# A change to a kernel

A Trainium2 kernel in Tile. Each change is traced through the code before it is run; then its result is given, and at the end why.

## The inputs

From the reference program:

~~~python
D_MODEL = 1024
BATCH = 1
SEQ = 1024
DEPTH = 1
GRID_W = 64
CTX_LEN = 256
MLSTM_HEADS = 4
MLSTM_DH = 128
MLSTM_W = MLSTM_HEADS * MLSTM_DH
MLSTM_CHUNK = 64
QK_CONV = 3
N_GATES = 4 * MLSTM_HEADS
ATTN_HEADS = 8
KV_HEADS = 2
ATTN_DH = 64
ATTN_W = ATTN_HEADS * ATTN_DH
KV_W = KV_HEADS * ATTN_DH
GQA_GROUP = ATTN_HEADS // KV_HEADS
WINDOW = 128
ATTN_BLOCK = 128
ROPE_BASE = 10000.0
ROPE_AXIS_PAIRS = ATTN_DH // 4
MIX_W = MLSTM_W + ATTN_W
IN_SPLITS = (2 * MLSTM_W, 3 * MLSTM_W, 4 * MLSTM_W, 4 * MLSTM_W + N_GATES,
             4 * MLSTM_W + N_GATES + ATTN_W, 4 * MLSTM_W + N_GATES + ATTN_W + KV_W)
IN_COLS = 4 * MLSTM_W + N_GATES + ATTN_W + 2 * KV_W
D_FF = 2816
FFN_CONV = 3
EPS = 1e-6
kernel_name = 'hymba_mlstm_swa_convglu_dit'
_drawn_inputs = setup_inputs
def setup_inputs(seed: int = 0) -> dict:
    key = jax.random.key(seed)
    ks = jax.random.split(key, 20)
    nrm = lambda k, shape, s: jax.random.normal(k, shape, jnp.float32) * s
    f_bias = jnp.linspace(3.0, 6.0, MLSTM_HEADS, dtype=jnp.float32)
    zero_h = jnp.zeros((MLSTM_HEADS,), jnp.float32)
    gate_base = jnp.stack([zero_h, f_bias, zero_h, f_bias]).reshape(-1)
    return {
        'x': nrm(ks[0], (BATCH, SEQ, D_MODEL), 1.0),
        'c': nrm(ks[1], (BATCH, D_MODEL), 1.0),
        'ctx': nrm(ks[2], (BATCH, CTX_LEN, D_MODEL), 1.0),
        'c_ctx': nrm(ks[3], (D_MODEL,), 1.0),
        'w_ada': nrm(ks[4], (DEPTH, D_MODEL, 6 * D_MODEL), 0.5 * D_MODEL ** -0.5),
        'b_ada': nrm(ks[5], (DEPTH, 6 * D_MODEL), 0.02),
        'norm_mix': 1.0 + nrm(ks[6], (DEPTH, D_MODEL), 0.02),
        'norm_ffn': 1.0 + nrm(ks[7], (DEPTH, D_MODEL), 0.02),
        'w_in': nrm(ks[8], (DEPTH, D_MODEL, IN_COLS), D_MODEL ** -0.5),
        'gate_b': gate_base[None, :] + nrm(ks[9], (DEPTH, N_GATES), 0.1),
        'qk_conv_w': nrm(ks[10], (DEPTH, QK_CONV, 2 * MLSTM_W), QK_CONV ** -0.5),
        'qk_conv_b': nrm(ks[11], (DEPTH, 2 * MLSTM_W), 0.02),
        'mlstm_norm': 1.0 + nrm(ks[12], (DEPTH, MLSTM_W), 0.02),
        'attn_sink': nrm(ks[13], (DEPTH, ATTN_HEADS), 0.5),
        'w_out': nrm(ks[14], (DEPTH, MIX_W, D_MODEL), MIX_W ** -0.5),
        'w_up': nrm(ks[15], (DEPTH, D_MODEL, 2 * D_FF), D_MODEL ** -0.5),
        'ffn_conv_w': nrm(ks[16], (DEPTH, FFN_CONV, D_FF), FFN_CONV ** -0.5),
        'ffn_conv_b': nrm(ks[17], (DEPTH, D_FF), 0.02),
        'w_down': nrm(ks[18], (DEPTH, D_FF, D_MODEL), D_FF ** -0.5),
        'final_norm': 1.0 + nrm(ks[19], (D_MODEL,), 0.02),
    }
def setup_inputs(seed=0):
    import zlib
    import numpy as np
    out = dict(_drawn_inputs(seed))
    spreads = {}
    factors = {'ctx': 3.172,
     'norm_mix': 8.0,
     'norm_ffn': 8.0,
     'qk_conv_b': 173.944,
     'mlstm_norm': 32.398,
     'attn_sink': 8.0,
     'ffn_conv_b': 23.414,
     'final_norm': 22.655}
    for name, (base, spread) in spreads.items():
        noise = np.random.default_rng([zlib.crc32(name.encode()), seed]).standard_normal(out[name].shape)
        drawn = base * np.exp(spread * noise) if base else spread * noise
        out[name] = jnp.asarray(drawn.astype(out[name].dtype))
    for name, factor in factors.items():
        out[name] = (out[name] * factor).astype(out[name].dtype)
    return out
~~~

## The kernel

This version passes the check below. Parts that the changes do not touch are left out, as marked.

~~~python
import collections
from contextlib import ExitStack
import numpy as np
import concourse.bass as bass
import concourse.tile as tile
from concourse import mybir
F32 = mybir.dt.float32
F32R = mybir.dt.float32r
BF16 = mybir.dt.bfloat16
AF = mybir.ActivationFunctionType
ALU = mybir.AluOpType
AX = mybir.AxisListType
PSUM = bass.MemoryType.PSUM
DRAM = bass.MemoryType.DRAM
P = 128
D = 1024
KT = D // P
SEQ = 1024
# ... lines 19 to 28 left out
NF = FF // P
# ... lines 30 to 32 left out
XW = 272
# ... lines 34 to 69 left out
def build(tc, I, out, dbg=None):
    nc = tc.nc
    dbg = dbg or {}
    V, S, G, T = nc.vector, nc.scalar, nc.gpsimd, nc.tensor
# ... lines 74 to 115 left out
    def hsl(part, kt, c):
        if c < NC:
            return hc[part][:, kt, c * P:(c + 1) * P]
        c -= NC
        return hl[c // 4][part][:, kt, c % 4 * P:(c % 4 + 1) * P]
    st = p1.enter_context(tc.tile_pool(name="st", bufs=2))
    def load_split(src, w, rawf=None, split=True, alloc=True, now=range(2)):
        room = lambda: [st.tile([P, KT, XW], F32R, name=n, tag=n)[:].rearrange("p a b -> p (a b)")[:, :KT * w]
                        .rearrange("p (k f) -> p k f", k=KT) for n in ("wh", "wl")]
        hi, lo = room() if alloc else (None, None)
# ... lines 126 to 129 left out
        def cut(q):
            ks, raw = slice(4 * q, 4 * q + 4), raws[q]
            S.copy(hi[:, ks, :w], raw[:, :, :w])
            V.tensor_tensor(out=lo[:, ks, :w], in0=raw[:, :, :w], in1=hi[:, ks, :w].bitcast(F32), op=ALU.subtract)
        if split:
# ... lines 135 to 137 left out
            return hi, lo
        for q in now:
            load(q)
        def rest(qs=range(2)):
            nonlocal hi, lo
            if hi is None:
                hi, lo = room()
            for q in qs:
                cut(q)
            return hi, lo
# ... lines 148 to 151 left out
    pk = pkk.enter_context(tc.tile_pool(name="pk", bufs=1, space=PSUM))
# ... lines 153 to 172 left out
    V.tensor_scalar(out=spc("qkc", 0, 32), in0=spc("qkc", 0, 32), scalar1=0.5, scalar2=None, op0=ALU.mult)
# ... lines 174 to 176 left out
    V.tensor_reduce(out=sel[:], in_=ident[:].rearrange("p (g v) -> p v g", g=4)[:, 0:2], axis=AX.X, op=ALU.add)
    S.activation(spc("c4", 0, 4 * KT), spc("c4", 0, 4 * KT), AF.Silu)
    V.tensor_reduce(out=spc("c", 0, 4), in_=ident[:].rearrange("p (q v) -> p q v", q=4), axis=AX.X, op=ALU.add)
# ... lines 180 to 189 left out
        V.tensor_scalar(out=xi[:], in0=xi[:], scalar1=rstd[:, c:c + 1], scalar2=None, op0=ALU.mult)
# ... lines 191 to 204 left out
    def ada_load(n, q, cut=1):
        if n == 3:
            wt = st.tile([P, KT, XW], F32R, name="wt", tag=("wh", "wl")[q])
            wa = wt[:].rearrange("p a b -> p (a b)")[:, 0:2048].bitcast(F32).rearrange("p (k f) -> p k f", k=4)
# ... lines 209 to 218 left out
    def ada_mm(n, q):
        if q == 0:
            if n in (0, 1):
                pas[-1] = pk.tile([P, SEQ], F32, name="pa", tag="pp")
# ... lines 223 to 229 left out
    def ada_vec(n):
# ... lines 231 to 234 left out
        k4 = slice(4 * half, 4 * half + 4)
        V.tensor_tensor(out=dst[:, k4], in0=pm[:, 0:8].rearrange("p (j c) -> p j c", j=4),
                        in1=bc(spc(("bsh_a", "bsc_a")[n // 2], 4 * half, 4), 2), op=ALU.add)
# ... lines 238 to 241 left out
    def modulate(half, grp, ks=range(4)):
        t0, w, j, dst = ((0, 256, 1, hc), (256, 512, 0, hl[0]), (768, 512, 0, hl[-1]))[grp]
        hhs = {}
        kts = [4 * half + k for k in ks]
        kts.sort(key=lambda kt: kt % 4 not in MV[grp])
        for kt in kts:
            hhs[kt] = ym[:, 3 + hn[0] % HB, :w]
            hn[0] += 1
            eng = V if kt % 4 in MV[grp] else G
            eng.tensor_scalar(out=hhs[kt], in0=xT[:, kt, t0:t0 + w], scalar1=modG[:, kt, j:j + 1],
                              scalar2=modS[:, kt, j:j + 1], op0=ALU.mult, op1=ALU.add)
        for kt in kts:
# ... lines 254 to 257 left out
    def mm3(ps, st_hi, st_lo, mv_hi, mv_lo, first, last):
        T.matmul(ps, st_hi, mv_hi, start=first, stop=False)
        T.matmul(ps, st_hi, mv_lo, start=False, stop=False)
        T.matmul(ps, st_lo, mv_hi, start=False, stop=last)
# ... lines 262 to 268 left out
        V.tensor_tensor(out=sv(dst), in0=sv(dst), in1=sv(ta[:])[:, :, ::-1], op=ALU.add)
    def px_mm(c, kts):
# ... lines 271 to 277 left out
        for kt in kts:
# ... lines 279 to 281 left out
        V.tensor_tensor(out=gates[:, c, :], in0=px[:, 0:16], in1=rwc("gate_b"), op=ALU.add)
# ... lines 283 to 383 left out
        V.tensor_scalar(out=rwc("gain"), in0=rwc("gain"), scalar1=0.5, scalar2=None, op0=ALU.mult)
# ... lines 385 to 416 left out
        V.scalar_tensor_tensor(out=fl(e_), in0=fl(z), scalar=-1.0, in1=fl(z), op0=ALU.mult, op1=ALU.min)
        S.activation(fl(e_), fl(e_), AF.Exp)
        V.tensor_scalar(out=fl(u_), in0=fl(e_), scalar1=2.0, scalar2=None, op0=ALU.add)
        V.reciprocal(fl(u_), fl(u_))
        V.tensor_tensor(out=fl(e_), in0=fl(e_), in1=fl(u_), op=ALU.mult)
        V.tensor_tensor(out=fl(u_), in0=fl(e_), in1=fl(e_), op=ALU.mult)
        V.tensor_scalar(out=fl(pz), in0=fl(u_), scalar1=1.0 / 15, scalar2=None, op0=ALU.mult)
        for k in (13, 11, 9, 7, 5, 3):
            V.scalar_tensor_tensor(out=fl(pz), in0=fl(pz), scalar=1.0 / k, in1=fl(u_), op0=ALU.add, op1=ALU.mult)
        V.scalar_tensor_tensor(out=fl(pz), in0=fl(pz), scalar=1.0, in1=fl(e_), op0=ALU.add, op1=ALU.mult)
        V.tensor_scalar(out=fl(z), in0=fl(z), scalar1=0.0, scalar2=None, op0=ALU.min)
        V.scalar_tensor_tensor(out=fl(lf), in0=fl(pz), scalar=-2.0, in1=fl(z), op0=ALU.mult, op1=ALU.add)
# ... lines 429 to 435 left out
        V.tensor_tensor(out=fl(a_), in0=fl(li), in1=fl(cum), op=ALU.subtract)
# ... lines 437 to 443 left out
        V.tensor_scalar(out=dg[:, 0], in0=ident[:40, :40], scalar1=cm[:, 0, P - 1:P], scalar2=None, op0=ALU.mult)
        V.tensor_scalar(out=dg[:, 1], in0=ident[:40, :40], scalar1=cm[:, 1, 0:1], scalar2=None, op0=ALU.mult)
# ... lines 446 to 458 left out
        V.tensor_tensor(out=fl(M_), in0=fl(m0), in1=fl(cmx), op=ALU.max)
        V.tensor_tensor(out=fl(gi), in0=fl(m0), in1=fl(M_), op=ALU.subtract)
        S.activation(fl(gi), fl(gi), AF.Exp)
        V.scalar_tensor_tensor(out=fl(gfl), in0=fl(cum), scalar=-1.0, in1=fl(M_), op0=ALU.mult, op1=ALU.subtract)
        V.tensor_scalar(out=fl(gfl), in0=fl(gfl), scalar1=88.0, scalar2=None, op0=ALU.min)
        S.activation(fl(gfl), fl(gfl), AF.Exp)
        V.tensor_tensor(out=fl(gw), in0=fl(a_), in1=fl(me), op=ALU.subtract)
        S.activation(fl(gw), fl(gw), AF.Exp)
        V.tensor_scalar(out=fl(gw), in0=fl(gw), scalar1=float(DH) ** -0.5, scalar2=None, op0=ALU.mult)
        V.tensor_tensor(out=fl(gd), in0=fl(m0), in1=fl(me), op=ALU.subtract)
# ... lines 469 to 477 left out
    def conv_silu(dst, ps, w, cb):
        return [lambda: S.activation(dst, ps[:, :w], AF.Identity, bias=spc("qkc", cb + 3), scale=spc("qkc", cb + 1)),
                None,
                lambda: V.scalar_tensor_tensor(out=dst[:, 1:w], in0=ps[:, 0:w - 1], scalar=spc("qkc", cb),
                                               in1=dst[:, 1:w], op0=ALU.mult, op1=ALU.add),
                lambda: V.scalar_tensor_tensor(out=dst[:, 0:w - 1], in0=ps[:, 1:w], scalar=spc("qkc", cb + 2),
                                               in1=dst[:, 0:w - 1], op0=ALU.mult, op1=ALU.add),
                None,
                lambda: S.activation(ps[:, :w], dst, AF.Tanh),
                None,
                lambda: V.scalar_tensor_tensor(out=dst, in0=ps[:, :w], scalar=1.0, in1=dst, op0=ALU.add, op1=ALU.mult)]
# ... lines 489 to 491 left out
    def dense(h, wkq, wvo, kT, qT, va):
# ... lines 493 to 498 left out
        def kq(which):
            pp = pk.tile([P, SEQ], F32, name="pp", tag="pp")
            pc_ = pd.tile([P, 512], F32, name="pc_", tag="d") if which == 0 else None
            cs = slice(which * P, which * P + P)
            cb = (which * H + h) * 4
            parts = ((0, 0), (1, 0), (0, 1))
            if which == 0:
                for kt in range(KT):
                    for (sw, part) in parts:
                        T.matmul(pc_[:, :CTX], wkq[sw][:, kt, cs], hc[part][:, kt, :], start=kt == 0 and sw + part == 0,
                                 stop=kt == KT - 1 and part == 1)
# ... lines 510 to 512 left out
            for kt in range(KT):
                for (sw, part) in parts:
                    for n in range(2):
                        T.matmul(pp[:, 512 * n:512 * n + 512], wkq[sw][:, kt, cs],
                                 hl[n][part][:, kt, :], start=kt == 0 and sw + part == 0, stop=kt == KT - 1 and part == 1)
                yield work(1.28)
            todo.extend(conv_silu(kT[:, CTX:] if which == 0 else qT[:], pp, SEQ, cb))
# ... lines 520 to 532 left out
        for kt in range(KT):
# ... lines 534 to 558 left out
    def mlstm(h, kT, qT, va):
# ... lines 560 to 624 left out
        def step(c, ps):
            T.matmul(ps, kwf[:, c], va[:, c], start=True, stop=True)
            nx = tp.tile([P, E1], F32, name="cst", tag="cst")
            if cf[0] is None:
                V.tensor_copy(nx[:], ps)
            else:
                V.scalar_tensor_tensor(out=nx[:], in0=cf[0], scalar=g1(gd, 0, c), in1=ps, op0=ALU.mult, op1=ALU.add)
            cf[0] = nx[:]
            cfs.append(nx[:])
        def first(c):
# ... lines 635 to 675 left out
        first(NC)
        tail = None
        yield
        for c in range(NC, NCH):
            if c + 1 < NCH:
                first(c + 1)
# ... lines 682 to 711 left out
        tiles = {}
# ... lines 713 to 745 left out
    def kprep(c):
# ... lines 747 to 754 left out
        hi, lo = (kT2[i][:, :, c * P:(c + 1) * P] for i in range(2))
        S.copy(hi, pv)
        V.tensor_tensor(out=lo, in0=pv, in1=hi.bitcast(F32), op=ALU.subtract)
    def qproj(i, b):
        px = pd.tile([P, 512], F32, name="px", tag="d")
        for kt in range(KT):
# ... lines 761 to 764 left out
        if i == 0:
            zs.append(pq.tile([P, 2, 2 * P], F32, name="z", tag="p_", bufs=PB, padded_shape=[P, 2, 321]))
# ... lines 767 to 771 left out
        V.scalar_tensor_tensor(out=qs[:, :, 1], in0=qh, scalar=float(ADH) ** -0.5, in1=qs[:, :, 0].bitcast(F32),
                               op0=ALU.mult, op1=ALU.subtract)
# ... lines 774 to 780 left out
    def load_wo(kt, room, eng, halves=False):
# ... lines 782 to 784 left out
        hi, lo = room()
        wos.append((hi, lo))
        for cs in (slice(0, 512), slice(512, D)) if halves else (slice(0, D),):
# ... lines 788 to 791 left out
            V.tensor_tensor(out=lo[:, cs], in0=raw[:, cs], in1=hi[:, cs].bitcast(F32), op=ALU.subtract)
# ... lines 793 to 807 left out
        V.tensor_tensor(out=vl, in0=rv, in1=vh.bitcast(F32), op=ALU.subtract)
# ... lines 809 to 856 left out
    for h in range(H):
# ... lines 858 to 860 left out
        else:
            wq = [wkq]
            late = lambda: wq.append(load_split(I["w_q"][1], 256, lambda: pq.tile([P, 4, 256], F32, name="wr", tag="rga")))
# ... lines 864 to 873 left out
            pq = rstk.enter_context(tc.tile_pool(name="pq", bufs=1, side="right"))
# ... lines 875 to 877 left out
        with tc.manual_schedule(engines=order_):
            dn = dense(h + 1, wkq, wvo, *nh) if nh else qgen()
            rate = RATE if nh else RATE3
            for n, _ in enumerate(mlstm(h, *cur)):
                if nh is None and n == LW3:
                    late()
# ... lines 884 to 933 left out
    class Wout:
# ... lines 935 to 951 left out
        def lo(self):
            r = lambda a: a[:].rearrange("p (j q) -> p j q", j=4)
            V.tensor_tensor(out=r(self.l), in0=self.src, in1=r(self.h).bitcast(F32), op=ALU.subtract)
        def mm(self, n, kt):
            if kt == 0:
                self.po = pO.tile([P, 512], F32, name="po", tag="o")
            ns, js = slice(512 * n, 512 * n + 512), slice(kt * P, kt * P + P)
            w = wos[self.k0 + kt]
            mm3(self.po[:], self.h[:, js], self.l[:, js], w[0][:, ns], w[1][:, ns], kt == 0, kt == 3)
        def add(self, n):
            ns = slice(512 * n, 512 * n + 512)
# ... lines 963 to 965 left out
    class Pair:
# ... lines 967 to 979 left out
        def S(self, j):
# ... lines 981 to 985 left out
            bs = slice(CTX + self.lb * P, CTX + (self.hb + 1) * P)
# ... lines 987 to 997 left out
        def ex(self, j):
            self.p[j] = pq.tile([P, 642], F32, name="p_", tag="p_", bufs=PB)
            S.activation(self.p[j][:, :self.nk + 1], self.sv[j], AF.Exp, bias=self.nm[:, j:j + 1], scale=1.0,
                         accum_out=self.ss[:, j:j + 1])
        def nrm(self):
            V.reciprocal(self.ss[:], self.ss[:])
            for j in range(2):
                w = slice(0, self.nk)
                G.tensor_scalar(out=self.p[j][:, w], in0=self.p[j][:, w], scalar1=self.ss[:, j:j + 1],
# ... lines 1007 to 1022 left out
        def lo(self, i):
            w = len(self.kr(i)) * 2 * P
            if w:
                self.pl[i] = pq.tile([P, 512], F32R, name="pl_", tag="QTo", bufs=3)
                V.tensor_tensor(out=self.pl[i][:, :w], in0=self.pt[i][:, :w], in1=self.ph[i][:, :w].bitcast(F32),
                                op=ALU.subtract)
        def pv(self, i):
            if i == 0:
                self.u = pU.tile([P, 2 * P], F32, name="u", tag="u")
            last = self.nkb - 1
            for m, part in enumerate((self.ph, self.pl)):
                for kk, kb in enumerate(self.kr(i)):
                    c = kb if kb < NC else self.lb + kb
                    T.matmul(self.u[:], vv[:, c, self.g], part[i][:, kk * 2 * P:(kk + 1) * 2 * P],
                             start=kb + m == 0, stop=kb == last and m == 1)
# ... lines 1038 to 1047 left out
    pSs = [(pk, "pp")]
    null = type("N", (), {"__getattr__": lambda s, n: (lambda *a: None)})()
    live = {}
# ... lines 1051 to 1056 left out
    def token(w, t):
        more[t, 1] += [w.load, w.tr]
        more[t, 2] += [w.hi]
        more[t + 1, 3] += [w.lo]
# ... lines 1061 to 1082 left out
    more[n - 3, 2] += [f0.hi, f0.lo]
# ... lines 1084 to 1087 left out
    live[0] = Pair(*pairs[0])
    live[0].sk(0)
    w0.load()
    for t in range(n + 2):
        blk, sub = divmod(t, 4)
        if sub == 0 and blk + 1 < NL:
            lq = load_q(blk + 1)
        if t in WOT:
            k = 4 + WOT.index(t)
            room = [wop.tile([P, D], F32R, name=f"wo{n}{k}")[:] for n in "hl"]
            with tc.issue_after(lq):
                wogs.append(load_wo(k, lambda room=room: room, G, True))
# ... lines 1100 to 1102 left out
        N, A, B, C, E = (live.get(t + 1 - i, null) for i in range(5))
        A.S(0)
        E.lo(2)
# ... lines 1106 to 1108 left out
        if t == 0:
# ... lines 1110 to 1112 left out
            pSs.append((pa_.enter_context(tc.tile_pool(name="pS", bufs=1, space=PSUM, side="right")), "s"))
# ... lines 1114 to 1116 left out
            w0.lo()
# ... lines 1118 to 1125 left out
        C.lo(0)
# ... lines 1127 to 1138 left out
        C.lo(1)
# ... lines 1140 to 1146 left out
    E.lo(2)
# ... lines 1148 to 1162 left out
    hbp = rst2.enter_context(tc.tile_pool(name="hbp", bufs=1, side="right", reuse_waits="tile"))
    hB = [hbp.tile([P, 7, 4, 512], F32R, name=f"hB{i}") for i in range(2)]
    tbk = ExitStack()
    tbp = tbk.enter_context(tc.tile_pool(name="tbp", bufs=1, side="right", reuse_waits="tile"))
    B11, B21, B22, T1, T2, T3, T4 = range(7)
    def split2(hi, lo, src):
        S.copy(hi, src)
        V.tensor_tensor(out=lo, in0=src, in1=hi.bitcast(F32), op=ALU.subtract)
    er = eW.tile([P, 2, 512], F32, name="er")
    e0 = [eW.tile([P, 2, 512], F32R, name=f"e0{n}") for n in "hl"]
    nc.sync.dma_start(er[:], I["w_up"][0, :, 0:2].rearrange("p q k f -> p q (k f)"))
    split2(e0[0][:], e0[1][:], er[:])
    flat = lambda a: a[:].rearrange("p a b -> p (a b)")
    pu = ExitStack()
    pA = pu.enter_context(tc.tile_pool(name="pA", bufs=2, space=PSUM, reuse_waits="tile"))
    pTk = ExitStack()
    pT = pTk.enter_context(tc.tile_pool(name="pT2", bufs=4, space=PSUM, side="right", reuse_waits="tile"))
    pOk = ExitStack()
    pO = pOk.enter_context(tc.tile_pool(name="pO2", bufs=2, space=PSUM, reuse_waits="tile"))
    ys, hns, rs, pts, raws, tbs = ({} for _ in range(6))
    sub = lambda e, o, x, y: e.tensor_tensor(out=o, in0=x, in1=y, op=ALU.subtract)
    yslice = lambda b: yTa[:, :, b * P:(b + 1) * P]
    def ysplit_h(b, eng=G):
        ys[b] = [t4.tile([P, 4, P], F32R, name=f"y{n}", tag=f"y{n}", bufs=3 if n == "h" else 2) for n in "hl"]
        eng.copy(ys[b][0][:], yslice(b)) if eng is S else eng.tensor_copy(ys[b][0][:], yslice(b))
    def ysplit_l(b):
        sub(V, ys[b][1][:], yslice(b), ys[b][0][:].bitcast(F32))
    def load_x(b):
        xs[b] = t3.tile([P, D], F32, name="x2", tag="x2")[:]
        nc.sync.dma_start(xs[b], x2_d[b][:])
    def wout_n(b, n):
        ns = slice(512 * n, 512 * n + 512)
        po = pO.tile([P, 512], F32, name="po", tag="o")
        yh, yl = ys[b]
        for kt in range(4):
            mm3(po[:], yh[:, kt], yl[:, kt], wos[4 + kt][0][:, ns], wos[4 + kt][1][:, ns], kt == 0, kt == 3)
        return lambda: V.tensor_tensor(out=xs[b][:, ns], in0=po[:], in1=xs[b][:, ns], op=ALU.add)
    def sq(b, n):
        if n == 0:
            hns[b] = t4.tile([P, D], F32, name="hn", tag="hn")
            rs[b] = t4.tile([P, 3], F32, name="r2", tag="r2")
        ns = slice(512 * n, 512 * n + 512)
        S.activation(hns[b][:, ns], xs[b][:, ns], AF.Square, accum_out=rs[b][:, n:n + 1])
        if n == 1:
            V.tensor_scalar(out=rs[b][:, 2:3], in0=rs[b][:, 0:1], scalar1=1.0 / D, scalar2=EPS, op0=ALU.mult, op1=ALU.add)
            S.activation(rs[b][:, 0:1], rs[b][:, 1:2], AF.Sqrt, bias=rs[b][:, 2:3], scale=1.0 / D)
    def norm_b(b, halves=False):
        V.reciprocal(rs[b][:, 0:1], rs[b][:, 0:1])
        if halves:
            S.activation(hns[b][:, 0:512], xs[b][:, 0:512], AF.Copy, scale=rs[b][:, 0:1])
            V.tensor_scalar(out=hns[b][:, 512:D], in0=xs[b][:, 512:D], scalar1=rs[b][:, 0:1], scalar2=None, op0=ALU.mult)
        else:
            S.activation(hns[b][:], xs[b], AF.Copy, scale=rs[b][:, 0:1])
    def trans(b, kts=None):
        w = 2 if b == 4 else 4
        if not kts:
            pts[b] = [pT.tile([P, 4, P], F32, name="pt", tag="t") for _ in range(KT // w)]
        else:
            pts.setdefault(b, [None] * 4)
            for i in sorted({kt // 2 for kt in kts}):
                pts[b][i] = pT.tile([P, 4, P], F32, name="pt", tag="t")
        for kt in kts or range(KT):
            T.transpose(pts[b][kt // w][:, kt % w], hns[b][:, kt * P:(kt + 1) * P], ident[:])
    def evac(b, kts=None):
        w = KT // len(pts[b])
        if b not in raws:
            raws[b] = (tbp.tile([P, 2, 4, P], F32, name="raw00") if b == 0 else
                       er[:].rearrange("p a (k t) -> p a k t", k=4) if b == 4 else
                       tbp.tile([P, 2, 4, P], F32, name="raw", tag=f"raw{b // 4}", bufs=RB1 if b > 4 else 2))
        for kt in kts or range(KT):
            ga, sh = ada2[:, 16 + kt:17 + kt], ada2[:, 8 + kt:9 + kt]
            o, i_ = raws[b][:, kt // 4, kt % 4], pts[b][kt // w][:, kt % w]
            if kt // w % 2 == 0:
                S.activation(o, i_, AF.Identity, bias=sh, scale=ga)
            else:
                V.tensor_scalar(out=o, in0=i_, scalar1=ga, scalar2=sh, op0=ALU.mult, op1=ALU.add)
    def split(eng, b, blk, w, src, defer=False):
        ts = slice(b % 4 * P, b % 4 * P + P)
        hi, lo = (hB[i][:, blk:blk + w, :, ts] for i in range(2))
        (V.tensor_copy if defer else S.copy)(hi, src)
        rest = lambda: sub(eng, lo, src, hi.bitcast(F32))
        return rest if defer else rest()
    def sum1(b):
        sub(V, raws[b - 4][:, 0], raws[b][:, 0], raws[b - 4][:, 0])
    def sum2(b):
        tbs[b] = tbp.tile([P, 1, 4, P], F32, name="tb", tag="tb", bufs=2)
        sub(V, tbs[b][:, 0], raws[b][:, 1], raws[b - 4][:, 0])
    def sum3(b, e=V):
        sub(e, raws[b][:, 0], raws[b][:, 1], raws[b][:, 0])
# ... lines 1252 to 1259 stand in the diff
        parts = [(raws[b][:, 0:1], T3), (raws[b - 4][:, 1:2], T4)]
        ts = slice(b % 4 * P, b % 4 * P + P)
        for src, blk in parts:
            S.copy(hB[0][:, blk:blk + 1, :, ts], src)
        def lo():
# ... lines 1265 to 1276 stand in the diff
                                        mybir.EngineType.Pool})
    fence.__enter__()
    ysplit_h(1, S)
    ysplit_h(5)
    ysplit_l(1)
    sq(0, 0)
    sq(0, 1)
    norm_b(0)
    load_x(5)
    late = None
    last = order[-1]
    for i, b in enumerate(order):
        prev = order[i - 1] if i else None
        pp = order[i - 2] if i > 1 else 0 if i == 1 else None
        add0 = wout_n(b, 0)
        if prev is not None:
            sq(prev, 1)
        if pp is not None:
            evac(pp)
        if prev is not None:
            norm_b(prev)
        if i + 2 < len(order):
            ysplit_h(order[i + 2])
        if i + 1 < len(order):
            ysplit_l(order[i + 1])
        lo = split(V if b == last else G, pp, B11, 2, raws[pp][:], True) if pp is not None and pp < 4 else None
        add0()
        sq(b, 0)
        if lo:
            lo()
        if late and b != last:
            late()()
            late = None
# ... lines 1310 to 1316 stand in the diff
        add1 = wout_n(b, 1)
        trans(prev if i else 0)
# ... lines 1319 to 1334 stand in the diff
    ps_a2 = pA.tile([P, 512], F32, name="pa2", tag="a")
    prod(ps_a2, e0, 1, B21, True, True)
    trans(4, (0, 1, 2, 3))
    pOk.close()
    pB = pu.enter_context(tc.tile_pool(name="pB", bufs=2, space=PSUM, reuse_waits="tile"))
    pb_.close()
    p2.close()
    a0p = top.enter_context(tc.tile_pool(name="a0p", bufs=1, reuse_waits="tile"))
    ar0 = a0p.tile([P, 512], F32, name="ar0")
    a0 = [a0p.tile([P, 512], F32R, name=f"a0{n}") for n in "hl"]
    f = ExitStack()
    fr = f.enter_context(tc.tile_pool(name="fr", bufs=1, reuse_waits="tile"))
    fw = f.enter_context(tc.tile_pool(name="fw", bufs=5, reuse_waits="tile"))
    add = lambda e, o, x, y: e.tensor_tensor(out=o, in0=x, in1=y, op=ALU.add)
    def load_R(m, ts=(0, 1), R=None):
        R = R or [fr.tile([P, 2 + 3 * t, 512], F32, name=f"R{'ab'[t]}", tag=f"R{t}") if t in ts else None for t in range(2)]
        for t in ts:
            R[t] = R[t] or fr.tile([P, 2 + 3 * t, 512], F32, name=f"R{'ab'[t]}", tag=f"R{t}")
            nc.sync.dma_start(R[t][:, 0:2], I["w_up"][m, :, 2 * t:2 * t + 2].rearrange("p q k f -> p q (k f)"))
        return R
    def sums_v(R, e=V):
        add(e, R[1][:, 2], R[1][:, 1], R[1][:, 0])
        sub(e, R[1][:, 3], R[1][:, 2], R[0][:, 0])
    def sums_g(R, e=V):
        sub(e, R[1][:, 4], R[0][:, 1], R[1][:, 3])
        sub(e, R[1][:, 1], R[0][:, 0], R[1][:, 1])
    def wsplit(R, n, eng=V):
        src = (R[0][:], R[1][:, 2:4], R[1][:, 0:2], R[1][:, 4:5])[n]
        w = src.shape[1]
        wt = [fw.tile([P, w, 512], F32R, name=f"w{n}{w}", tag=f"w{n}{w}", bufs=5 if w == 2 else 2) for n in "hl"]
        S.copy(wt[0][:], src)
# ... lines 1366 to 1378 stand in the diff
    split_t1(7)
    split_t1(4)
    S.copy(ar0[:], ps_a[:])
    sum2(7)
    sum2(4)
    split_t2(7)
    split_t2(4)
    pTk.close()
    pC = pu.enter_context(tc.tile_pool(name="pC", bufs=4, space=PSUM, side="right", reuse_waits="tile"))
# ... lines 1388 to 1394 stand in the diff
    sum3(7)
    sum3(4)
    split(V, 7, T3, 1, raws[7][:, 0:1])
    split(V, 4, T3, 1, raws[4][:, 0:1])
    sum4(7)
    sum4(4)
    split(V, 7, T4, 1, raws[3][:, 1:2])
    split(V, 4, T4, 1, raws[0][:, 1:2])
    prod(ps0["e"], wA, 1, T3, True, True)
    prod(ps0["d"], wA, 0, T4, True, True)
    sp_order = tc.manual_schedule(engines={mybir.EngineType.SP})
    sp_order.__enter__()
    blocks = [m for j in range(KD) for m in (j, j + KD)]
    R = load_R(blocks[1])
    tbk.close()
    fsk = ExitStack()
    fs = fsk.enter_context(tc.tile_pool(name="fs", bufs=2, side="right", reuse_waits="tile"))
    h1, h2_ = slice(0, 512), slice(512, 1024)
    class Block:
        def __init__(self, i, W, before):
            self.i, self.m, self.W, self.before = i, blocks[i], W, before
            self.w = lambda k: spc("ffc", 4 * self.m + k)
        def rooms(self):
            self.u2 = fs.tile([P, 512], F32, name="u2", tag="u2")
            self.u3 = fs.tile([P, 512], F32, name="u3", tag="u3", bufs=1)
            self.av = fs.tile([P, SEQ], F32, name="av", tag="av", bufs=1)
        def pe(self, n):
            if n in "abced":
                setattr(self, n, newp(n))
            ps, wt, j, blk = {"a": (0, 0, B11), "b": (1, 1, T2), "A": (0, 1, B21), "c": (1, 0, T1), "e": (2, 1, T3),
                              "d": (2, 0, T4), "C": (3, 0, B22)}[n], None, None, None
            wt, j, blk = ps
            prod(getattr(self, n.lower()), self.W[wt], j, blk, n not in "AC", True)
        def sn_(self):
            self.sn = fs.tile([P, 512], F32, name="sn", tag="sn")
            S.copy(self.sn[:], self.a[:])
        def u2_(self):
            self.rooms()
            add(V, self.u2[:], self.b[:], self.sn[:])
            self.u2c = self.u2
        def av2(self):
            add(V, self.u3[:], self.e[:], self.u2[:])
            add(V, self.av[:, h2_], self.c[:], self.u3[:])
        def av1(self):
            add(V, self.av[:, h1], self.d[:], self.u3[:])
        def ident_(self):
            self.tt = fs.tile([P, SEQ], F32, name="tt", tag="tt")
            S.activation(self.tt[:], self.av[:], AF.Identity, bias=self.w(3), scale=self.w(1))
        def vt_(self):
            self.vt = fs.tile([P, 512], F32, name="vt", tag="vt", bufs=1)
            add(V, self.vt[:], self.c[:], self.u2c[:])
        def taps(self):
            tt, av = self.tt, self.av
            V.scalar_tensor_tensor(out=tt[:, 1:], in0=av[:, 0:SEQ - 1], scalar=self.w(0), in1=tt[:, 1:],
                                   op0=ALU.mult, op1=ALU.add)
            V.scalar_tensor_tensor(out=tt[:, 0:SEQ - 1], in0=av[:, 1:], scalar=self.w(2), in1=tt[:, 0:SEQ - 1],
                                   op0=ALU.mult, op1=ALU.add)
        def gelu(self):
            S.activation(self.tt[:], self.tt[:], AF.Gelu_apprx_tanh)
        def mul1(self):
            V.tensor_tensor(out=self.tt[:, h1], in0=self.a[:], in1=self.tt[:, h1], op=ALU.mult)
        def mul2(self):
            G.tensor_tensor(out=self.tt[:, h2_], in0=self.vt[:], in1=self.tt[:, h2_], op=ALU.mult)
        def combine(self):
            tt, put = self.tt, lambda n, src: nc.sync.dma_start(act_d[n, self.m % KD][:], src)
            put(("a11", "a12")[self.m >= KD], tt[:, h1])
            if self.m < KD:
                s3 = fs.tile([P, 512], F32, name="s3", tag="s3", bufs=1)
                sub(G, s3[:], tt[:, h1], tt[:, h2_])
                put("s3", s3[:])
                return
            put("a22", tt[:, h2_])
            p = self.before.tt
            add(G, p[:, h2_], p[:, h2_], tt[:, h2_])
            put("s1", p[:, h2_])
            sub(G, p[:, h1], p[:, h2_], p[:, h1])
            put("s2", p[:, h1])
            sub(G, tt[:, h1], tt[:, h1], p[:, h1])
            put("s4", tt[:, h1])
    def wblock(k, d, kt):
        return I["w_down"][(KD * k + kt) * P:(KD * k + kt + 1) * P, 512 * d:512 * d + 512]
    B = Block(0, None, None)
    B.rooms()
    u2b = fs.tile([P, 512], F32, name="u2b", tag="u2")
    B.a, B.c, B.d, B.e, B.u2c = ar0, ps0["c"], ps0["d"], ps0["e"], u2b
    W = {0: wsplit(R, 0)}
    C = Block(1, W, B)
    C.pe("a")
    add(V, B.u2[:], ps0["b"][:], ar0[:])
    sums_v(R)
    add(V, ar0[:], ps_a2[:], ar0[:])
    add(V, u2b[:], ps0["f"][:], B.u2[:])
    W[1] = wsplit(R, 1)
    C.sn_()
    sums_g(R)
    B.av2()
    W[2] = wsplit(R, 2)
    B.av1()
    B.ident_()
    W[3] = wsplit(R, 3)
    R = load_R(blocks[2])
    for i in range(1, NF):
        last = i == NF - 1
        if i > 1:
            C = Block(i, W, B)
            C.pe("a")
            C.sn_()
        W = {}
        def split_w(*ns):
            for n in ns:
                if not last:
                    W[n] = wsplit(R, n)
        if i == 1:
            C.pe("b")
            C.u2_()
            split_w(0)
            Rn = load_R(blocks[3], (0,))
            B.vt_()
            B.taps()
            B.gelu()
            for n in "Aced":
                C.pe(n)
            C.av2()
            sums_v(R)
            C.av1()
            split_w(1)
            B.mul1()
            B.mul2()
            C.ident_()
            sums_g(R)
            B.combine()
            split_w(2, 3)
            R = load_R(blocks[3], (1,), Rn)
            C.pe("C")
            B = C
            continue
        B.vt_()
        B.taps()
        B.gelu()
        B.mul1()
# ... lines 1535 to 1543 stand in the diff
        if i == NF - 2:
            nc.sync.dma_start(er[:], I["w_down"][0:2 * P, 0:512].rearrange("(k p) f -> p k f", p=P))
            nc.sync.dma_start(ar0[:], act_d["a11", 0][:])
        B.combine()
        if last:
            split2(e0[0][:], e0[1][:], er[:])
            split2(a0[0][:], a0[1][:], ar0[:])
        C.pe("e")
        C.pe("d")
        C.av2()
        if i == 2:
            sums_v(R)
            split_w(0)
        if last:
            C.pe("C")
            break
        sums_g(R)
        split_w(1)
        Rn = load_R(blocks[i + 2], (0,)) if i < NF - 2 else None
        split_w(2)
        C.av1()
        C.ident_()
        split_w(3)
        R = Rn and load_R(blocks[i + 2], (1,), Rn)
        C.pe("C")
        B = C
    f.close()
    g = ExitStack()
    gb = g.enter_context(tc.tile_pool(name="gb", bufs=1, reuse_waits="tile"))
    gw = g.enter_context(tc.tile_pool(name="gw", bufs=DB, reuse_waits="tile"))
    PAIRS = [range(k, min(k + 2, KD)) for k in range(0, KD, 2)]
    NP = len(PAIRS)
    pair = lambda pool, n, **kw: pool.tile([P, 2, 512], F32, name=n, **kw)
    b11 = [er] + [pair(gb, f"b11_{k}") for k in range(1, 4)]
    single = lambda dt, n: gb.tile([P, 512], dt, name=n)
    a1, a1h, a6, a1l, a7 = (single(dt, n) for dt, n in ((F32, "a1"), (F32R, "a1h"), (F32, "a6"), (F32R, "a1l"), (F32, "a7")))
    early = [None, pair(gb, "ae1"), pair(gb, "ae2")]
    names = ("m1", "m6", "m2", "m7", "m5", "m4", "m3")
    steps = [(p, k) for p in names for k in range(NP)]
    left = {"m1": "a11", "m6": "s2", "m2": "a12", "m7": "s3", "m5": "s1", "m4": "a22", "m3": "s4"}
    raws, ops = {}, {}
    def wpair(dst, k, d, j):
        n = len(PAIRS[j])
        r0 = (KD * k + PAIRS[j][0]) * P
        nc.sync.dma_start(dst[:, 0:n], I["w_down"][r0:r0 + n * P, 512 * d:512 * d + 512].rearrange("(k p) f -> p k f", p=P))
    def apair(dst, n, kts):
        for x, kt in enumerate(kts):
            nc.sync.dma_start(dst[:, x], act_d[n, kt][:])
    def halves2(srcs, n, tag, g):
        pool = gw if (g - 1) % 3 < 2 else gt
        t = [pool.tile([P, 2, 512], F32R, name=tag + x, tag=tag + x, bufs=None if pool is gw else 1) for x in "hl"]
        x = 0
        for src in srcs:
            w = src.shape[1]
            split2(t[0][:, x:x + w], t[1][:, x:x + w], src)
            x += w
        return t
    nc.sync.dma_start(a1[:], act_d["a11", 1][:])
    for j in range(1, 4):
        wpair(b11[j], 0, 0, j)
        if j < 3:
            apair(early[j], "a11", PAIRS[j])
    for a, kt in ((a6, 6), (a7, 7)):
        nc.sync.dma_start(a[:], act_d["a11", kt][:])
    w0 = [[e[:, k] for e in e0] for k in range(2)]
    split2(a1h[:], a1l[:], a1[:])
    ops[0] = w0, [[a[:] for a in a0], [a1h[:], a1l[:]]]
    C.av1()
    def cut(n):
        j = n % NP
        m = len(PAIRS[j])
        W_, A_ = raws.pop(n)
        if n == len(steps) - 1:
            wt, at = ([e0[y][:, x] for x in range(2)] for y in range(2))
            split2(*wt, W_[:, 0])
            split2(*at, A_[:, 0])
            ops[n] = [wt], [at]
            return
        wt, at = halves2([W_[:, 0:m]], m, "d", n), halves2(A_ if type(A_) is list else [A_[:, 0:m]], m, "a", n)
        ops[n] = [[t[:, x] for t in wt] for x in range(m)], [[t[:, x] for t in at] for x in range(m)]
# ... lines 1624 to 1649 left out
    halves = (slice(0, 512), slice(512, D))
# ... lines 1651 to 1654 left out
    def load(n):
# ... lines 1656 to 1658 left out
        W_ = {"m1": b11, "m6": b11, "m7": b22, "m4": b11}[p][j] if p in ("m1", "m6", "m7", "m4") else raw()
        blk = {"m1": (0, 0), "m2": (1, 0), "m3": (1, 1), "m5": (0, 1)}.get(p)
        if blk:
            wpair(W_, *blk, j)
# ... lines 1663 to 1665 left out
        A_ = pair(gt, "ar", tag="ar", bufs=3)
# ... lines 1667 to 1671 left out
    def norm1(b, d):
        S.activation(jk_(512), os_[b][:, halves[d]], AF.Square, accum_out=rn[b][:, d:d + 1])
        if d == 0:
            V.tensor_scalar(out=rn[b][:, 2:3], in0=rn[b][:, 0:1], scalar1=1.0 / D, scalar2=EPS, op0=ALU.mult, op1=ALU.add)
            G.tensor_tensor(out=os_[b][:, 0:512], in0=os_[b][:, 0:512], in1=fnr[:, 0:512], op=ALU.mult)
# ... lines 1677 to 1679 left out
        V.scalar_tensor_tensor(out=o[:, 512:D], in0=o[:, 512:D], scalar=r, in1=fnr[:, 512:D], op0=ALU.mult, op1=ALU.mult)
# ... lines 1681 to 1687 left out
        V.scalar_tensor_tensor(out=o[:], in0=o[:], scalar=r, in1=fnr[:], op0=ALU.mult, op1=ALU.mult)
# ... lines 1689 to 1701 left out
    def after_m4(i):
        b = 4 + i
        t = tmp_()
        V.tensor_tensor(out=t[:], in0=Y[i][:], in1=gfr[:, 0:512], op=ALU.mult)
        sub(V, os_[b][:, 0:512], os_[b][:, 0:512], t[:])
# ... lines 1707 to 1714 left out
    after = {"m1": lambda i: S.copy(us[i][:], X[i][:]), "m6": lambda i: add(V, us[i][:], Y[i][:], us[i][:]),
             "m2": after_m2, "m7": after_m7, "m5": after_m5, "m4": after_m4}
    products = [("m1", X, True), ("m6", Y, True), ("m2", X, False), ("m7", Y, True), ("m5", X, True), ("m4", Y, True),
                ("m3", X, False)]
    def dprod(ps, w, ac, i, first, last, fresh):
        js = slice(i * P, i * P + P)
        for n, (sa, sw) in enumerate(((0, 0), (0, 1), (1, 0))):
            T.matmul(ps[:], ac[sa][:, js], w[sw], start=first and n == 0, stop=last and n == 2,
                     skip_group_check=not fresh)
# ... lines 1724 to 1726 left out
    for t, (p, ps, fresh) in enumerate(products):
        for j in range(NP):
# ... lines 1729 to 1732 left out
            for x, kt in enumerate(PAIRS[j]):
                for i in range(4):
                    dprod(ps[i], ops[n][0][x], ops[n][1][x], i, fresh and kt == 0, kt == KD - 1, fresh)
# ... lines 1736 to 1744 left out
            if n + 2 in raws:
                q, k = steps[n + 2]
                m = len(PAIRS[k])
                W_ = raws[n + 2][0]
                if q == "m5":
                    W_ = W_[:, 0:m]
                    sub(V, W_, W_, more.pop(n + 2)[:, 0:m])
                cut(n + 2)
                if q == "m2":
                    sub(V, b11[k][:, 0:m], b11[k][:, 0:m], W_[:, 0:m])
            if n == len(steps) - 4:
                cut(n + 3)
            if n in sums:
                k = sums[n]
                m = len(PAIRS[k])
                sub(V, b22[k][:, 0:m], b22[k][:, 0:m], rows.pop(k)[:, 0:m])
# ... lines 1761 to 1774 left out
        if p == "m4":
            part = lambda f_, *bs: [lambda b=b: f_(b) for b in bs]
            todo = [None] + todo
            plan = [todo[1:3], part(size2, 4, 5) + todo[3:4], part(size2, 6) + part(end2, 4, 5) + todo[4:5],
                    part(size2, 7) + part(end2, 6) + part(after_m3, 0), part(end2, 7) + part(after_m3, 1) + part(end1, 0),
                    part(after_m3, 2) + part(end1, 1), part(after_m3, 3) + part(end1, 2, 3)]
# ... lines 1781 to 1792 left out
def host_pack(inp):
# ... lines 1794 to 1806 left out
    for h in range(H):
        s = slice(h * DH, (h + 1) * DH)
# ... lines 1809 to 1874 left out
~~~

## The check

Each version is built for the chip and then run in the instruction-level simulator with its race detector on. The run must end, and the outputs must be finite and agree with the reference within bounds. A version can fail by a data race, a semaphore race, a deadlock, NaN or inf, wrong values, a read of memory that it has not written, or a refusal by the build. The simulator fills memory that was never written with NaN and refuses most reads of bytes that still belong to an earlier tile. Tile gives a tile its slot at its first write; tiles of one tag take their slots in the order in which the code first writes them, while other ready work may be reordered; a deadlock over slots is found when the kernel is built.

## Change 1, to the kernel above

~~~diff
--- before.py
+++ after.py
@@ -1252,8 +1252,8 @@
     def sum4(b, e=V):
         sub(e, raws[b - 4][:, 1], raws[b - 4][:, 1], tbs[b][:, 0])
     def sum34(b):
-        sum3(b, G)
-        sum4(b, G)
+        sum3(b)
+        sum4(b)
     split_t1 = lambda b: split(V, b, T1, 1, raws[b - 4][:, 0:1])
     split_t2 = lambda b: split(V, b, T2, 1, tbs[b][:])
     def split34(b):
@@ -1265,12 +1265,13 @@
             for src, blk in parts:
                 sub(V, hB[1][:, blk:blk + 1, :, ts], src, hB[0][:, blk:blk + 1, :, ts].bitcast(F32))
         return lo
-    def prod(ps, wt, j, blk, first, last, kts=range(4)):
-        for kt in kts:
-            ks = slice(kt * P, kt * P + P)
-            for (sw, part) in ((0, 0), (0, 1), (1, 0)):
-                T.matmul(ps[:], wt[sw][:, j, ks], hB[part][:, blk, kt, :], start=first and kt == 0 and sw + part == 0,
-                         stop=last and kt == 3 and sw == 1, skip_group_check=not first)
+    def prod(ps, wt, j, blk, first, last, by_part=False):
+        parts = ((0, 0), (0, 1), (1, 0))
+        for kt, (sw, part) in ([(kt, p_) for p_ in parts for kt in range(4)] if by_part else
+                               [(kt, p_) for kt in range(4) for p_ in parts]):
+            T.matmul(ps[:], wt[sw][:, j, kt * P:kt * P + P], hB[part][:, blk, kt, :],
+                     start=first and kt == 0 and sw + part == 0, stop=last and kt == 3 and sw == 1,
+                     skip_group_check=not first)
     load_x(1)
     order = [1, 5, 2, 6, 3, 7, 4]
     fence = tc.manual_schedule(engines={mybir.EngineType.PE, mybir.EngineType.DVE, mybir.EngineType.Activation,
@@ -1310,7 +1311,6 @@
         if pp is not None and pp >= 4:
             sum1(pp)
             sum2(pp)
-            sum34(pp)
             split(V, pp, B22, 1, raws[pp][:, 1:2])
             split_t1(pp)
             late = lambda a=pp: split34(a)
@@ -1319,16 +1319,16 @@
         add1()
         if pp is not None and pp >= 4:
             split_t2(pp)
+            sum34(pp)
         if b != last:
             nc.sync.dma_start(x2_d[b][:], xs[b])
         if i + 2 < len(order):
             load_x(order[i + 2])
     ps_a = pA.tile([P, 512], F32, name="pa", tag="a")
     prod(ps_a, e0, 0, B11, True, True)
-    lo = late()
+    late()()
     sq(4, 1)
     norm_b(4, True)
-    lo()
     nc.scalar.dma_start(x2_d[4][:], xs[4])
     evac(7)
     trans(4, (4, 5, 6, 7))
@@ -1366,13 +1366,14 @@
         sub(eng, wt[1][:], src, wt[0][:].bitcast(F32))
         return wt
     R = load_R(0)
-    sums_v(R, G)
-    sums_g(R, G)
+    sums_v(R)
     evac(4, range(4, 8))
-    sum1(7)
+    sub(V, R[1][:, 4], R[0][:, 1], R[1][:, 3])
+    sub(G, R[1][:, 1], R[0][:, 0], R[1][:, 1])
     split(V, 7, B22, 1, raws[7][:, 1:2])
     split(V, 4, B22, 1, raws[4][:, 1:2])
     wB = wsplit(R, 3)
+    sum1(7)
     evac(4, range(4))
     sum1(4)
     wS = wsplit(R, 1)
@@ -1388,7 +1389,7 @@
     newp = lambda n: (pA if n == "a" else pB if n in "fb" else pC).tile([P, 512], F32, name="p" + n,
                                                                     tag={"a": "a", "f": "b", "b": "b"}.get(n, "c"))
     ps0 = {n: newp(n) for n in "fcbed"}
-    prod(ps0["f"], wB, 0, B22, True, True)
+    prod(ps0["f"], wB, 0, B22, True, True, True)
     prod(ps0["c"], wS, 0, T1, True, True)
     prod(ps0["b"], wS, 1, T2, True, True)
     wA = wsplit(R, 2)
@@ -1535,9 +1536,9 @@
         B.mul2()
         C.pe("b")
         C.u2_()
-        if not last and i > 2:
-            sums_v(R)
         if i > 2:
+            if not last:
+                sums_v(R)
             split_w(0)
         C.pe("A")
         C.pe("c")
~~~

### Trace

1. The diff, hunk by hunk.
- `sum34` now calls `sum3(b)` and `sum4(b)` with default engine V instead of G. It touches `raws[b][:, 0]`, `raws[b - 4][:, 1]` and `tbs[b]`.
- `prod` loses `kts` and gains `by_part`. It touches the matmul order in one PSUM tile and the start/stop flags.
- In the `order` loop, `sum34(pp)` moves from before `split(V, pp, B22, ...)` to after `split_t2(pp)`.
- After the loop, `lo = late()` ... `lo()` becomes `late()()` before `sq(4, 1)`.
- At `load_R(0)`, `sums_v` moves from G to V. The two parts of `sums_g` come after `evac(4, range(4, 8))`, one on V and one on G. `sum1(7)` moves after `wB = wsplit(R, 3)`.
- `prod(ps0["f"], ...)` passes `by_part=True`.
- The guards on `sums_v(R)` and `split_w(0)` in the block loop are nested differently.

2. Do the engine moves in `sum34` give legal operands? `sum3` is `raws[b][:, 1] - raws[b][:, 0]` into `raws[b][:, 0]`. `sum4` is `raws[b-4][:, 1] - tbs[b][:, 0]` in place. All are SBUF F32 tiles of 128 partitions starting at partition 0, so both inputs share a quadrant. Each in-place output is exactly one input's pattern. The Trainium skill's vector page gives `tensor_tensor` no 2-port mode, so the split-half hazard of overlapping operands does not arise. Legal on V.

3. Does moving `sum34` change a value that another line reads? For pp = 5 (i = 3), the new order is:
- `sum1`: raws[1][0] = raws[5][0] - raws[1][0].
- `sum2`: tbs[5] = raws[5][1] - raws[1][0].
- `split B22` reads raws[5][1].
- `split_t1` reads raws[1][0].
- `add1` and `trans(2)` follow.
- `split_t2` reads tbs[5].
- `sum3` writes raws[5][0], and `sum4` writes raws[1][1] from tbs[5].

None of the splits now ahead of `sum34` reads raws[5][0] or raws[1][1], so T1, T2 and B22 get their old values. `sum3` reads raws[5][1], which nothing alters, and `sum1` has already taken raws[5][0].

4. Is `late` called before `sum34`? `late = lambda a=pp: split34(a)` is only stored at i = 3. It runs as `late()()` at i = 4, where b = 3 is not `last`, after iteration 3 traced `sum34(5)`. For pp = 6, it is stored at i = 5. At i = 6, b = 4 is `last`, so it is skipped and runs after the loop, when `sum34(6)` has been traced at the end of i = 5. Both cases read the T3 and T4 sources after they are formed.

5. Does B11 still get the untouched raws[pp-4][1]? `split(..., B11, 2, raws[pp][:], True)` for tile 1 runs at i = 2 with its `lo()` in the same trip. For tile 2 this happens at i = 4. `sum4(5)` is at i = 3 and `sum4(6)` at i = 5, both later. The subtract of that split is on G, and `sum4` is now on V. This write after a cross-engine read is over a tile access that Tile tracks and gives a semaphore.

6. Do the slots still turn over? `raw0` has 2 buffers for tiles 1, 2 and 3. Tile 3 is written by `evac(3)` at i = 6 and takes tile 1's slot, whose last reader is `split34(5)` at i = 4. `raw1` has RB1 buffers, whose value is left out. Even with one buffer, `evac(6)` at i = 5 follows `split34(5)` at i = 4, and `evac(7)` follows `late()()`. `tb` has 2 buffers for tbs[5], tbs[6], tbs[7] and tbs[4]. tbs[7] takes the slot of tbs[5], which was last read at i = 3. Every release stands earlier in the code than the write that needs it.

7. `late()()` before `sq(4, 1)`. The V subtracts of T3/T4 now precede the V reciprocal in `norm_b(4, True)`. They need only the S copies made just before them, inside `split34`. Nothing there waits on `sq(4, 1)`. The old name `lo` has no later use in this stretch, so no stale callable is reached.

8. `prod` by hand. The default list gives kt 0 with (0,0),(0,1),(1,0), up to kt 3 ending (1,0): 12 matmuls as before, start on the first and stop on the last. The by-part list gives (0,0) for kt 0..3, (0,1) for kt 0..3, and (1,0) for kt 0..3. Start needs kt = 0 and sw + part = 0, true only for the first. Stop needs kt = 3 and sw = 1, true only for the twelfth. The same 12 products are summed. Could another group open in the bank midway? `f` has its own [P, 512] F32 tile, one full bank, so no other group's start clears it. The PSUM page says matmul writes land in issue order, which suits the single group.

9. Does any call still pass `kts`? The printed calls are `prod(ps_a, ...)`, `prod(ps_a2, ...)`, the ps0 ones, and `Block.pe` with `n not in "AC", True`. All are positional with six arguments, except the one with a seventh `True`. The sixth remains `last`, so none is misread.

10. The R sums for block 0. `sums_v(R)`: R1[2] = R1[1] + R1[0], R1[3] = R1[2] - R0[0]. Next V makes R1[4] = R0[1] - R1[3], and G makes R1[1] = R0[0] - R1[1]. Does G overwrite R1[1] before V reads it for R1[2]? The V read is traced first, so Tile orders the G write after it. R1[4] does not read R1[1]. The G in-place subtract stays within each core's own partitions. `wsplit(R, 3)` reads R1[4], `wsplit(R, 1)` reads R1[2:4], and `wsplit(R, 2)` reads R1[0:2]. All come after their producers.

11. V now waits on the R DMA before `evac(4, range(4, 8))`. Could the DMA wait on that evac through the `fr` space taken over from `p2`? Among the tiles of the pools closed there beside `p2`, hns[4] is read by PE in `trans(4, ...)`. Those transposes need `pT` slots: (4..7) takes tile 3's pair, read by `evac(3)` at i = 6, and (0..3) takes tile 7's pair, read by `evac(7)`. Neither needs `evac(4)`. `raws[4]` is `er` and sits outside `fr`. All of the DMA's predecessors are traced before it, so no cycle forms; only time is lost.

12. `sum1(7)` after `wsplit(R, 3)`. Its result raws[3][0] is read first by `split_t1(7)`, and later by `sum2(7)`; both stand after it. `split(V, 7, B22, ...)` reads raws[7][:, 1:2], written by `evac(7)`. `evac(4, range(4, 8))` fills er[1] before `split(V, 4, B22, ...)`, and er[0] is filled before `sum1(4)`. The `wh1`/`wl1` tiles keep their two buffers and their order.

13. Block loop guard. For i = 2, both forms skip. For i > 2 and not last, both do `sums_v` then `split_w(0)`. At i = NF - 1, `sums_v` is skipped and `split_w` does nothing. The instruction streams are identical, with no touch of a None R.

14. Weighing. No new tile, tag or size appears, so space is unchanged. The riskiest new access is the later `sum34(pp)` against `split34`, closed by `late()()` running only in the next trip or after the loop. Next comes V waiting on the R load ahead of `evac(4, ...)`, closed by the `pT` slots having been freed by `evac(3)` and `evac(7)`. The forecast is that the version passes.

Verdict before the run: it passes the check (chance of passing: 94 in 100).

### Result

The version passed the check. It also gave the right result on a Trainium2 chip.

## Why change 1 passed

A near version deadlocked:

~~~text
DeadlockException: Deadlock detected!
Tile raw_7965 (needed by I-7970, InstTensorScalarPtr from kernel.py::1238) is waiting for a slot of tag 'raw1' of pool 'tbp' (bufs=1); all of that tag's slots are held by raw_7834.
Tile pt_7995 (needed by I-7997, InstMatmult from kernel.py::1225) is waiting for a slot of tag 't' of pool 'pT2' (bufs=4); all of that tag's slots are held by pt_7932, pt_7933, pt_7976, pt_7977.
Tile Rb_8152 (needed by I-8154, InstDMACopy from kernel.py::1353) is waiting for a slot of tag 'R1' of pool 'fr' (bufs=1); all of that tag's slots are held by Rb_8022.
[cut]
~~~

From that version to this one (the hunks that bear on the fault; 4 others are left out):

~~~diff
--- before.py
+++ after.py
@@ -1326,10 +1327,9 @@
     ps_a = pA.tile([P, 512], F32, name="pa", tag="a")
     prod(ps_a, e0, 0, B11, True, True)
-    lo = late()
+    late()()
     sq(4, 1)
     norm_b(4, True)
     nc.scalar.dma_start(x2_d[4][:], xs[4])
     evac(7)
-    lo()
     trans(4, (4, 5, 6, 7))
     ps_a2 = pA.tile([P, 512], F32, name="pa2", tag="a")
~~~

The place most easily broken is the `raw1` slot. `evac(7)` writes a new `raw` tile of that tag, while the old one, `raws[6]`, is still read by the T3 subtract inside the callable that `late()` returns. Here `late()()` stands before `evac(7)`, so the Vector engine issues that last read first and the slot can be released.

In the near version `lo = late()` came early, but `lo()` stood after `evac(7)`. Under `fence`, which fixes the engine orders, the Vector half of `evac(7)` was ahead of the only subtract that could free the slot. The message gives this pair: `raw_7965`, needed by the `InstTensorScalarPtr` I-7970, waits for `raw1` with `bufs=1`, held by `raw_7834`, likely `raws[6]`. The `pT2` wait likely follows: `trans(4, (0, 1, 2, 3))` needs the pair that the blocked `evac(7)` has yet to read. The `R1` wait is likely also downstream.

The kernel before the change was safe too, because its `lo()` stood before `evac(7)`. The deciding rule is that, in a fixed engine order, the last reader of a full tag's tile must precede the write that needs the slot when both are on that engine. It comes from the message and the code. The near version had no program, so nothing of it reached a chip.

The trace in hindsight. The forecast was right. Step 6 decided it: it took the case of one `raw1` buffer and closed it with `evac(7)` following `late()()`; the message confirms `bufs=1`. Step 6 had the value of `RB1` left out and covered it by taking the tightest case. Step 11 rested partly on unprinted pool placement, for the space that `fr` takes over from `p2`; the build settles that no cycle arises there. Its `pT2` count agrees with the message: four slots in two pairs. Step 14 ranked the later `sum34(pp)` and the R load as riskiest and left out the `raw1` handover that broke the near version, though step 6 had already closed it.

To carry over. When a deferred callable that reads an old tile is moved within a manual schedule, check that it still runs before the write that takes the slot of that tile's tag, counting the tag's buffers at their fewest when the number is not printed.
